# A change to a kernel

A Trainium2 kernel in Tile for eight cores. Each change is traced through the code before it is run; then its result is given, and at the end why.

## The inputs

From the reference program:

~~~python
D_MODEL = 1024
BATCH = 1
SEQ = 1024
DEPTH = 1
NSA_HEADS = 8
NSA_KV_GROUPS = 2
NSA_HEAD_DIM = 64
NSA_REP = NSA_HEADS // NSA_KV_GROUPS
NSA_BRANCHES = 3
CMP_STRIDE = 16
CMP_BLOCK = 2 * CMP_STRIDE
CMP_HIDDEN = 2 * NSA_HEAD_DIM
SLC_BLOCK = 64
SLC_TOPK = 8
WINDOW = 512
Q_BLOCK = 128
RET_HEADS = 4
RET_HEAD_DIM = 128
RET_CHUNK = 128
N_BRANCH = 2
BRANCH_WIDTH = NSA_HEADS * NSA_HEAD_DIM
D_FF = -(-8 * D_MODEL // (3 * 256)) * 256
EPS = 1e-6
NEG_INF = -1e9
FORCE_BONUS = 1e4
Q_W = NSA_HEADS * NSA_HEAD_DIM
KV_W = NSA_BRANCHES * 2 * NSA_KV_GROUPS * NSA_HEAD_DIM
NSA_GATE_W = NSA_HEADS * NSA_BRANCHES
RET_W = 4 * RET_HEADS * RET_HEAD_DIM
MERGE_W = N_BRANCH * D_MODEL
N_IN = Q_W + KV_W + NSA_GATE_W + RET_W + MERGE_W
kernel_name = 'hybrid_nsa_retention_block'
_drawn_inputs = setup_float32
def setup_float32(seed: int = 0) -> dict:
    key = jax.random.key(0)
    ks = jax.random.split(key, 16)
    f32 = jnp.float32
    def nrm(k, shape, scale):
        return jax.random.normal(k, shape, f32) * scale
    def gain(k, shape):
        return 1.0 + 0.01 * jax.random.normal(k, shape, f32)
    L, dh = DEPTH, NSA_HEAD_DIM
    return {
        'x': jax.random.normal(ks[0], (BATCH, SEQ, D_MODEL), f32),
        'norm1_g': gain(ks[1], (L, D_MODEL)),
        'w_in': nrm(ks[2], (L, D_MODEL, N_IN), D_MODEL ** -0.5),
        'nsa_q_norm': gain(ks[3], (L, dh)),
        'nsa_k_norm': gain(ks[4], (L, NSA_BRANCHES, dh)),
        'cmp_pe': nrm(ks[5], (L, 2, CMP_BLOCK, dh), 0.1),
        'cmp_w1': nrm(ks[6], (L, 2, CMP_BLOCK, dh, CMP_HIDDEN), (CMP_BLOCK * dh) ** -0.5),
        'cmp_w2': nrm(ks[7], (L, 2, CMP_HIDDEN, dh), CMP_HIDDEN ** -0.5),
        'ret_gn_g': gain(ks[8], (L, RET_HEADS, RET_HEAD_DIM)),
        'w_branch': nrm(ks[9], (L, N_BRANCH, BRANCH_WIDTH, D_MODEL), BRANCH_WIDTH ** -0.5),
        'w_out': nrm(ks[10], (L, D_MODEL, D_MODEL), D_MODEL ** -0.5),
        'norm2_g': gain(ks[11], (L, D_MODEL)),
        'ffn_w_gate': nrm(ks[12], (L, D_MODEL, D_FF), D_MODEL ** -0.5),
        'ffn_w_up': nrm(ks[13], (L, D_MODEL, D_FF), D_MODEL ** -0.5),
        'ffn_w_down': nrm(ks[14], (L, D_FF, D_MODEL), D_FF ** -0.5),
    }
def setup_float32(seed=0):
    import zlib
    import numpy as np
    out = dict(_drawn_inputs(seed))
    spreads = {}
    factors = {'norm1_g': 6.837,
     'nsa_q_norm': 8.0,
     'nsa_k_norm': 8.0,
     'cmp_pe': 3.299,
     'ret_gn_g': 8.0,
     'norm2_g': 8.0}
    for name, (base, spread) in spreads.items():
        noise = np.random.default_rng([zlib.crc32(name.encode()), seed]).standard_normal(out[name].shape)
        drawn = base * np.exp(spread * noise) if base else spread * noise
        out[name] = jnp.asarray(drawn.astype(out[name].dtype))
    for name, factor in factors.items():
        out[name] = (out[name] * factor).astype(out[name].dtype)
    return out
def setup_inputs():
    return {k: jnp.asarray(v).astype(jnp.bfloat16) for k, v in setup_float32(0).items()}
~~~

## The kernel

This version passes the check below. Parts that the changes do not touch are left out, as marked.

~~~python
import numpy as np
import ml_dtypes
import concourse.bass as bass
from concourse import mybir
BF = mybir.dt.bfloat16
F32 = mybir.dt.float32
AF = mybir.ActivationFunctionType
OP = mybir.AluOpType
AX = mybir.AxisListType
NEG = -1e9
EPS = 1e-6
def input_shard_spec():
    return {"x": (None, ("core_a", "core_b", "hbm"), None)}
def _tables():
    bf = ml_dtypes.bfloat16
    p = np.arange(128)
    h2, i = p // 64, p % 64
    cf, cb, qa = [], [], []
    for pid in range(8):
        g, j, r = pid // 4, pid % 4, pid // 2
        gam = 1.0 - 2.0 ** (-5.0 - r)
        F = [np.stack([np.full(128, gam ** 128.0), (h2 == 0) * 1.0, (h2 == 1) * 1.0], 1)]
        B = []
        s = np.arange(4)
        n = np.arange(63)
# ... lines 26 to 32 stand in the diff
        bon = np.where(jb > cur, NEG, np.where(forced, 1e4, 0.0))
# ... lines 34 to 39 stand in the diff
        diag = np.where(kk[None, :] <= q[:, None], 0.0, NEG)
        lo = np.where(kk[None, :] > q[:, None], 0.0, NEG)
        B += [diag, lo]
        for m in (diag, lo):
            mt = m.T.reshape(2, 128, 128)
            B.append(mt.transpose(1, 0, 2)[:, :, 0:64].reshape(128, 128))
        B.append(np.broadcast_to(gam ** (p + 1.0), (128, 128)))
        A = np.zeros((128, 4, 2, 32))
        for hp in range(2):
            A[:, :, hp, 0] = A[:, :, hp, 1] = (2.0 ** -(4.0 * g + 2 * h2 + hp + 1))[:, None]
        B.append(A[:, 0].reshape(128, 64))
        cb.append(np.concatenate(B, 1))
        qa.append(A.transpose(3, 1, 2, 0).reshape(32, 1024))
# ... lines 53 to 56 left out
    ce = 16 * np.arange(64) + 31
    ka[0, 1024:], ka[1, 1024:] = 128 * (ce // 128), ce % 128
# ... lines 59 to 64 left out
    cp = np.concatenate([np.eye(128), ov], 1)
    return (np.stack(cf).astype(np.float32), np.stack(cb).astype(bf), np.stack(qa).astype(bf), ka.astype(bf), cp.astype(bf), kd.astype(np.float32))
def kernel(tc, ins, outs):
    from contextlib import ExitStack
    nc = tc.nc
    V, S, G, T = nc.vector, nc.scalar, nc.gpsimd, nc.tensor
# ... lines 71 to 78 left out
    cpd = nc.inline_tensor(cp_np, name="cpd")
    kdd = nc.inline_tensor(kd_np, name="kdd")
    NP = cp_np.shape[1]
    NF, NB = cf_np.shape[2], cb_np.shape[2]
    groups = [list(range(8))]
    win = ins["w_in"][0].rearrange("(k p) n -> p k n", p=128)
    es = ExitStack()
    with es:
        cst = es.enter_context(tc.sbuf_pool(name="cst", bufs=1, side="left"))
        per = es.enter_context(tc.sbuf_pool(name="per", bufs=1, side="right", reuse_waits="tile"))
        ps = es.enter_context(tc.psum_pool(name="ps", bufs=1))
        S.preload_act_table_set("natural_log_exp_and_others")
# ... lines 91 to 98 stand in the diff
        def wdma(out, in_):
            n = out.shape[1] // 2
            for h in range(2):
                sdma(out[:, h * n:(h + 1) * n], in_[:, h * n:(h + 1) * n])
        rings = [(per, "w8", 9)]
        def w8(shape):
            p_, tag, n = rings[-1]
            return p_.tile(shape, BF, name=tag, tag=tag, bufs=n)
        def bank(tag="S"):
            return ps.tile([128, 512], F32, name=tag, tag=tag, bufs=2)
        def bankb(tag="tr"):
            return ps.tile([128, 1024], BF, name=tag, tag=tag, bufs=1)
        def bank1(tag="acc"):
            return ps.tile([128, 512], F32, name=tag, tag=tag, bufs=1)
        rab = cst.tile([128, 8, 32], F32, name="rab")
        rq = cst.tile([128, 8, 256], BF, name="rq")
        KT = [cst.tile([96, 1024], BF, name=f"KT{b}") for b in range(2)]
        vaug = cst.tile([128, 8, 194], BF, name="vaug")
        rret = cst.tile([128, 8, 512], BF, name="rret")
        rr = cst.tile([128, 8, 128], BF, name="rr")
        ry = cst.tile([128, 8, 128], BF, name="ry")
        KTr = [KT[b][0:64, :].rearrange("p (r f) -> p r f", r=8) for b in range(2)]
        es2 = ExitStack()
        cc = es2.enter_context(tc.collective(replica_groups=groups, shared_outs=[rab[:], rq[:], KTr[0], KTr[1], vaug[:], rret[:], rr[:], ry[:]], sems=7))
# ... lines 123 to 126 left out
        at_ = attp.__enter__()
        early = tc.sbuf_pool(name="early", bufs=1, side="right")
        ep = early.__enter__()
        g1B = ep.tile([128, 1024], BF, name="g1B")
        sdma(g1B[:], ins["norm1_g"][0].partition_broadcast(128))
        cbp = cst.tile([128, NP], BF, name="cbp")
        ld(out=cbp[:], in_=cpd[:, :])
        def wcols(c0, n):
            t_ = w8([128, 8, n])
            if n > 256:
                wdma(t_[:], win[:, :, c0:c0 + n])
            else:
                sdma(t_[:], win[:, :, c0:c0 + n])
            return t_
# ... lines 141 to 143 left out
        ld(out=gq[:, 0:1], in_=ins["nsa_q_norm"][0].rearrange("(d o) -> d o", o=1))
        ld(out=gq[:, 1:4], in_=ins["nsa_k_norm"][0].rearrange("b d -> d b"))
        wzg = ep.tile([128, 8, 24], BF, name="wzg")
        ld(out=wzg[:], in_=win[:, :, 1280:1304])
        wc = wcols(512, 256)
        pe = ep.tile([32, 2, 64], BF, name="pe")
        ld(out=pe[:], in_=ins["cmp_pe"][0].rearrange("v l d -> l v d"))
        w1 = w8([128, 32, 128])
        for kv in range(2):
            for lh in range(2):
                sdma(w1[kv * 64:(kv + 1) * 64, lh * 16:(lh + 1) * 16], ins["cmp_w1"][0, kv].rearrange("l d f -> d l f")[:, lh * 16:(lh + 1) * 16])
        QT = [at_.tile([96, 4, 2, 2, 64], BF, name=f"QT{b}") for b in range(2)]
        KC = at_.tile([96, 64], BF, name="KC")
        for b in (1, 0):
            ld(out=KT[b][64:96, :], in_=kad[:, 0:1024])
        ld(out=KC[64:96, :], in_=kad[:, 1024:1088])
        ld(out=QT[1][64:96].rearrange("p a b c d -> p (a b c d)"), in_=qad[ds(pid, 1), :, :].rearrange("o p c -> p (o c)"))
        cb = at_.tile([128, NB], BF, name="cb")
        sdma(cb[:], cbd[ds(pid, 1), :, :].rearrange("o p c -> p (o c)"))
        w2 = at_.tile([128, 2, 64], BF, name="w2")
        ld(out=w2[:], in_=ins["cmp_w2"][0].rearrange("v f d -> f v d"))
        kdec = cst.tile([128, 4], F32, name="kdec")
# ... lines 166 to 209 stand in the diff
        eps = cst.tile([128, 1], F32, name="eps")
        V.memset(eps[:], EPS)
        oned = cst.tile([128, 128], BF, name="oned")
        V.memset(oned[:], 1.0 / 128)
        qm = ep.tile([128, 8, 256], BF, name="qm")
        vmt = ep.tile([128, 8, 194], BF, name="vm")
        vm = vmt[:, :, 0:130].rearrange("p s (b d) -> p s b d", b=2)
        G.memset(vmt[:], 1.0)
        rm = ep.tile([128, 8, 4, 128], BF, name="rm")
        G.memset(rm[:, :, 2:4, :], 0.0)
        def rs_(t_):
            S.activation(t_, t_, AF.Ln, bias=eps[0:t_.shape[0], :])
            S.activation(t_, t_, AF.Exp, scale=-0.5)
        es.enter_context(tc.manual_schedule(engines={mybir.EngineType.PE, mybir.EngineType.Activation, mybir.EngineType.DVE, mybir.EngineType.Pool}))
        ss = cst.tile([128, 1], F32, name="ss")
        h = ep.tile([128, 1024], BF, name="h")
        S.activation(h[:], x_t[:], AF.Square, scale=1.0 / 32, accum_out=ss[:])
        rs_(ss[:])
        hT = cst.tile([128, 8, 128], BF, name="hT")
        tp = bankb()
        for n in range(2):
            hs = slice(n * 512, (n + 1) * 512)
            V.scalar_tensor_tensor(h[:, hs], x_t[:, hs], ss[:], g1B[:, hs], OP.mult, OP.mult)
        for k in range(8):
            T.transpose(tp[:, k * 128:(k + 1) * 128], h[:, k * 128:(k + 1) * 128], ident)
        for n in range(2):
            V.tensor_copy(hT[:, n * 4:n * 4 + 4].rearrange("p a b -> p (a b)"), tp[:, n * 512:(n + 1) * 512])
        def rowproj(w, n, tag="Z"):
            pt = bank(tag)
            for k in range(8):
                T.matmul(pt[:, 0:n], lhsT=hT[:, k], rhs=w[:, k, 0:n], start=(k == 0), stop=(k == 7))
            return pt
        def colproj(pt, w, c):
            for k in range(8):
                T.matmul(pt[:, c * 128:(c + 1) * 128], lhsT=w[:, k, c * 128:(c + 1) * 128], rhs=hT[:, k], start=(k == 0), stop=(k == 7))
# ... lines 245 to 250 stand in the diff
        qsm = ep.tile([128, 8], F32, name="qsm")
        qh = ep.tile([128, 8, 64], BF, name="qh")
        S.activation(qsq[:], pqv, AF.Square, scale=0.125)
        V.tensor_reduce(qsm[:], qsq[:], AX.X, OP.add)
        rs_(qsm[:])
        pkvb = rowproj(wkv, 512)
        for n in range(2):
            V.tensor_tensor(qh[:, n * 4:n * 4 + 4], pqv[:, n * 4:n * 4 + 4], qsm[:, n * 4:n * 4 + 4].unsqueeze(2).to_broadcast([128, 4, 64]), OP.mult)
        pkv = pkvb[:].rearrange("p (b v g d) -> p b v g d", b=2, v=2, g=2)
        kh = ep.tile([128, 2, 2, 64], BF, name="kh")
        ksq = ep.tile([128, 2, 2, 64], F32, name="ksq")
        ksm = ep.tile([128, 2, 2], F32, name="ksm")
# ... lines 263 to 295 stand in the diff
                    V.tensor_scalar(km[:, b, gg * 4:(gg + 1) * 4, :], src, kg[:, b + 1:b + 2], None, OP.mult)
        nk = 0
# ... lines 298 to 331 stand in the diff
                    c = part * 16
                    T.matmul(pts[kv][:, c:c + 16], lhsT=w1[kv * 64:(kv + 1) * 64, part * 16 + l, :], rhs=kvp[kv * 64:(kv + 1) * 64, part, :, l], start=(l == 0), stop=(l == 15))
        hab = ep.tile([128, 8, 4, 8], F32, name="hab")
# ... lines 335 to 343 stand in the diff
                pt = bank("Z")
                for c in range(4):
                    colproj(pt, wr[n], c)
                src = pt[:].rearrange("p (r c) -> p r c", r=4)
                for hf in range(2):
                    if n == 0:
                        S.copy(rmv[:, :, hf, 0, :], src)
                    else:
                        S.mul(rmv[:, :, hf, 1, :], src, 128.0 ** -0.5)
            else:
                pt = rowproj(wr[2], 512)
                src = pt[:].rearrange("p (r h c) -> p r h c", r=4, h=2)
                for hf in range(2):
                    cs_ = slice(hf * 64, (hf + 1) * 64)
                    S.copy(rmv[:, :, hf, 2, cs_], src[:, :, hf, :])
                for hf in range(2):
                    cs_ = slice(hf * 64, (hf + 1) * 64)
                    V.tensor_tensor(rmv[:, :, hf, 3, cs_], src[:, :, hf, :], kdec[:].unsqueeze(2).to_broadcast([128, 4, 64]), OP.mult)
                inc = cc.remote_dma_broadcast_einops(rret[:], rm[:].rearrange("p s a c -> p s (a c)"), remote_sem=cc.sems[4], rearrange=a2a)
# ... lines 363 to 388 stand in the diff
        gav = vaug[:].rearrange("p (s b) f -> p s b f", b=2)[:, :, ds((pid // 2) % 2, 1), :]
        def gates():
            sgD = at_.tile([128, 4, 2, 64], BF, name="sgD")
            V.tensor_copy(sgD[64:76], gav[64:76, :, :, 130:194].to_broadcast([12, 4, 2, 64]))
            tg = bankb()
            for s in range(4):
                T.transpose(tg[:, s * 12:(s + 1) * 12], sgD[64:76, s].rearrange("p a i -> p (a i)"), ident[64:76, 64:76])
# ... lines 396 to 414 stand in the diff
            hv = hid0[:].rearrange("p (v a) n -> p v a n", a=2)
            V.tensor_tensor(hid[:], hv[:, :, 0, 0:63], hv[:, :, 1, 1:64], OP.add)
            ge = at_.tile([128, 2, 63], F32, name="ge")
            V.tensor_tensor(ge[:], hid[:], hid[:], OP.mult)
# ... lines 419 to 484 stand in the diff
                for hp in range(2):
                    a = s * 2 + hp
                    T.matmul(pOc[:, a * 64:(a + 1) * 64], lhsT=PTc[0:63, s, hp], rhs=VC[0:63, :], start=True, stop=True)
            yc_ = at_.tile([128, 4, 2, 64], F32, name="yc_")
            V.tensor_tensor(yc_[:], pOc[:].rearrange("p (s h d) -> p s h d", s=4, h=2), gt[:, :, :, 0:1].to_broadcast([128, 4, 2, 64]), OP.mult)
            G.tensor_tensor(ya[:], ya[:], yc_[:], OP.add)
        def aug_write(b, s0, s1):
            tA = bankb()
            for s in range(s0, s1):
                for hp in range(2):
                    c = (s * 2 + hp) * 128
                    T.transpose(tA[64:96, c:c + 128], A[:, b, s, hp, :], ident)
            S.copy(QT[b][64:96, s0:s1].rearrange("p a b c d -> p (a b c d)"), tA[64:96, s0 * 256:s1 * 256])
        yT = cst.tile([128, 8, 128], BF, name="yT")
# ... lines 499 to 503 left out
        def max_group(b, s, m):
            kq = kgroups(b, s)[m]
            K = 83 if b == 0 else 67
            pt = bank("S")
# ... lines 508 to 513 left out
        def att_aug(b, s):
            V.tensor_reduce(A[:, b, s, :, 2], pm[:, b, s, :, 0:len(kgroups(b, s))], AX.X, OP.max, negate=True)
            aug_write(b, s, s + 1)
        PTs = {}
        def exp_group(b, s, m):
# ... lines 519 to 522 left out
            pt = bank("T")
# ... lines 524 to 529 left out
        def att_pv(b, s):
            kgs = kgroups(b, s)
            PT = PTs[b, s]
            po = bank1()
            for hp in range(2):
                for m, kq in enumerate(kgs):
                    for kt in range(2):
                        T.matmul(po[:, hp * 65:(hp + 1) * 65], lhsT=PT[:, m, kt, hp * 128:(hp + 1) * 128], rhs=vaug[:, kq * 2 + kt, b * 65:(b + 1) * 65],
                                 start=(m == 0 and kt == 0), stop=(m == len(kgs) - 1 and kt == 1))
            pov = po[:, 0:130].rearrange("p (h d) -> p h d", h=2)
            cd = at_.tile([128, 2], F32, name="cd", tag="cd", bufs=2)
            V.reciprocal(cd[:], pov[:, :, 64])
            V.tensor_tensor(cd[:], cd[:], gt[:, s, :, b + 1], OP.mult)
            if b == 1:
                V.tensor_tensor(ya[:, s], pov[:, :, 0:64], cd[:].unsqueeze(2).to_broadcast([128, 2, 64]), OP.mult)
            else:
                for hp in range(2):
                    V.scalar_tensor_tensor(ya[:, s, hp], pov[:, hp, 0:64], cd[:, hp:hp + 1], ya[:, s, hp], OP.mult, OP.add)
        def zipped(a, b):
            na, nb = (len(kgroups(*a)) if a else 0), (len(kgroups(*b)) if b else 0)
            for m in range(max(na, nb)):
                if m < na:
                    max_group(*a, m)
                if m < nb:
                    exp_group(*b, m)
        def att_fin(s):
            yb = at_.tile([128, 128], BF, name="yb", tag="yb", bufs=2)
            V.tensor_copy(yb[:], ya[:, s].rearrange("p h d -> p (h d)"))
            ty = bankb()
            T.transpose(ty[:, 0:128], yb[:], ident)
            V.tensor_copy(yT[:, 2 * s:2 * s + 2, :], ty[:, 0:128].unsqueeze(1).to_broadcast([128, 2, 128]))
        rv4 = rret[:].rearrange("p r (a c) -> p r a c", a=4)
        oT = cst.tile([128, 8, 128], BF, name="oT")
        st = at_.tile([128, 8, 128], F32, name="st")
        stb = at_.tile([128, 8, 128], BF, name="stb")
# ... lines 565 to 585 stand in the diff
            pt = bank("Z")
            for c in range(4):
                T.matmul(pt[:, c * 128:(c + 1) * 128], lhsT=rv4[:, n * 4 + c, 1, :], rhs=rv4[:, n * 4 + c, 0, :], start=True, stop=True)
            at = at_.tile([128, 4, 128], BF, name="at", tag="at", bufs=2)
            V.tensor_tensor(at[:], pt[:].rearrange("p (c i) -> p c i", c=4), DT.unsqueeze(1).to_broadcast([128, 4, 128]), OP.mult)
            ret_at.append(at)
        def ret4(n):
            po = bank("Z")
            for c in range(4):
                ch = n * 4 + c
                if ch > 0:
                    T.matmul(po[:, c * 128:(c + 1) * 128], lhsT=stb[:, ch], rhs=qdT[:, ch], start=True, stop=False)
                T.matmul(po[:, c * 128:(c + 1) * 128], lhsT=rv4[:, ch, 2, :], rhs=ret_at[n][:, c], start=(ch == 0), stop=True)
            S.copy(oT[:, n * 4:(n + 1) * 4].rearrange("p a b -> p (a b)"), po[:])
            if n == 1:
                inc = cc.remote_dma_broadcast_einops(rr[:], oT[:], remote_sem=cc.sems[5], rearrange=a2a)
                cc.wait_inc(cc.sems[5], inc, acquire=[rr[:]])
        yr = cst.tile([128, 4, 128], BF, name="yr")
        yrf = yr[:].rearrange("p a b -> p (a b)")
        yc = cst.tile([128, 512], F32, name="yc")
        yR = cst.tile([128, 4, 128], BF, name="yR")
        def gn1():
            rv = rr[:].rearrange("p (r h) f -> p r h f", h=2)
            V.tensor_tensor(yr[:], rv[:, :, 0], rv[:, :, 1], OP.add)
            pmu = bank("Z")
            T.matmul(pmu[:], lhsT=oned[:], rhs=yrf, start=True, stop=True)
            V.tensor_tensor(yc[:], yrf, pmu[:], OP.subtract)
        def gn2():
            ysq = at_.tile([128, 512], BF, name="ysq")
            S.activation(ysq[:], yc[:], AF.Square)
            pv = bank("Z")
            T.matmul(pv[:], lhsT=oned[:], rhs=ysq[:], start=True, stop=True)
            yrs = at_.tile([128, 512], F32, name="yrs")
            S.activation(yrs[:], pv[:], AF.Ln, bias=eps[:])
            S.activation(yrs[:], yrs[:], AF.Exp, scale=-0.5)
            V.tensor_tensor(yc[:], yc[:], yrs[:], OP.mult)
            V.tensor_tensor(yR[:].rearrange("p a b -> p (a b)"), yc[:], sgr[:].rearrange("p a b -> p (a b)"), OP.mult)
        def free_early():
            early.__exit__(None, None, None)
            er = es.enter_context(tc.sbuf_pool(name="er", bufs=1, side="right", reuse_waits="tile"))
            rings.append((er, "w8b", 3))
# ... lines 627 to 691 stand in the diff
        fdn = []
        def load_dn(b):
            t_ = w8([128, 4, 1024]) if b < 5 else lp.tile([128, 2, 1024], BF, name="fd5")
            wdma(t_[:, 0:len_(b)], ffd[2][:, b * 4:b * 4 + len_(b), :])
            fdn.append(t_)
        for b in range(2):
            load_dn(b)
        rings.append(rings[0])
        for n in range(6 + 3, 12):
            load_gu(n)
        rings.pop()
        load_dn(2)
        load_dn(3)
        rings.append(rings[0])
        load_dn(4)
        rings.pop()
        load_dn(5)
        mx = lp.tile([128, 8, 128], BF, name="mx")
        def branch(br, n):
            u = bank("S" if br else "T")
# ... lines 712 to 728 left out
        for n in range(2):
            pt = bank("Z")
# ... lines 731 to 752 left out
        for b in range(6):
            nch = len_(b)
            W = nch * 128
# ... lines 756 to 765 left out
        every = [per.tile([128, 8, 512], BF, name="w8", tag="w8", bufs=9) for n in range(2)]
# ... lines 767 to 781 left out
~~~

## The check

Each version is built for the chip and then run in the instruction-level simulator with its race detector on. The run must end, and the outputs must be finite and agree with the reference within bounds. A version can fail by a data race, a semaphore race, a deadlock, NaN or inf, wrong values, a read of memory that it has not written, or a refusal by the build. The simulator fills memory that was never written with NaN and refuses most reads of bytes that still belong to an earlier tile. Tile gives a tile its slot at its first write; tiles of one tag take their slots in the order in which the code first writes them, while other ready work may be reordered; a deadlock over slots is found when the kernel is built. The race detector takes semaphore waits and drains, with what follows from them, as order. Queue order serves between TensorE's matmuls and transposes, except in the row-tile case below; on another engine it does not order a compute instruction's write after an earlier compute instruction's read, whatever the distance. It also counts as data races, when nothing orders them, two engines on one PSUM bank and 32-partition quadrant, reads included; two matmuls from different row tiles of one tiling mode into one bank and quadrant; and two Pool instructions in which different Q7 cores both read or both write the same 16 partitions, the cores being counted from each operand's start partition. A wait on an engine's compute instruction covers its earlier compute instructions. Most reads of SBUF or PSUM bytes last written under another tensor's name are refused, padding included.

## Change 1, to the kernel above

~~~diff
--- before.py
+++ after.py
@@ -26,7 +26,6 @@
         t = 256 * s[None, :] + 64 * j + i[:, None]
         ok = ((16 * n[None, None, :] + 31) <= t[:, :, None]).reshape(128, 252)
         B.append(np.where(ok, 0.0, NEG))
-        B.append(ok * 1.0)
         jb = np.arange(16)[None, None, :]
         cur = (4 * s + j)[None, :, None]
         forced = (jb == 0) | (jb == cur) | (jb == cur - 1)
@@ -34,6 +33,8 @@
         F.append(np.broadcast_to(bon, (128, 4, 16)).reshape(128, 64))
         rel = p[None, :] - p[:, None]
         F.append(np.where(rel >= 0, gam ** np.maximum(rel, 0.0), 0.0))
+        F.append(ok.reshape(128, 4, 63).any(2) * 1.0)
+        F.append((i[:, None] == i[None, :]) * 1.0)
         cf.append(np.concatenate(F, 1))
         kk = np.arange(256)
         q = 64 * j + i
@@ -91,8 +92,11 @@
         ld = nc.sync.dma_start
         stream = []
         Sync = mybir.DependencyInfo(mybir.DependencyClass.Sync, mybir.DependencyReason.DATA)
+        gate = []
         def sdma(out, in_):
             ins_ = ld(out=out, in_=in_)
+            if gate:
+                tc.add_manual_dep(ins_.ins, gate.pop().ins.name, Sync, reason="send first")
             if len(stream) >= 3:
                 tc.add_manual_dep(ins_.ins, stream[-3].ins.name, Sync, reason="pace")
             stream.append(ins_)
@@ -166,44 +170,18 @@
         ld(out=kdec[:], in_=kdd[:, :])
         cf = at_.tile([128, NF], F32, name="cf")
         ld(out=cf[:], in_=cfd[ds(pid, 1), :, :].rearrange("o p c -> p (o c)"))
-        wr = [wcols(1304 + n * 512, 512) for n in range(3)]
         gn = cst.tile([128, 4], BF, name="gn")
         ld(out=gn[:], in_=ins["ret_gn_g"][0].rearrange("r e -> e r"))
-        zw = [wcols(2840 + n * 512, 512) for n in range(5)]
-        wbr = []
-        for n in (1, 0):
-            t_ = w8([128, 4, 1024])
-            wdma(t_[:], ins["w_branch"][0, n].rearrange("(k p) d -> p k d", p=128))
-            wbr.insert(0, t_)
-        wo = []
-        for n in range(2):
-            t_ = w8([128, 4, 1024])
-            wdma(t_[:], ins["w_out"][0].rearrange("(k p) d -> p k d", p=128)[:, n * 4:(n + 1) * 4, :])
-            wo.append(t_)
-        g2B = cst.tile([128, 1024], BF, name="g2B")
-        ld(out=g2B[:], in_=ins["norm2_g"][0].partition_broadcast(128))
-        ffd = [ins["ffn_w_gate"][0].rearrange("(k p) n -> p k n", p=128), ins["ffn_w_up"][0].rearrange("(k p) n -> p k n", p=128),
-               ins["ffn_w_down"][0].rearrange("(k p) n -> p k n", p=128)]
-        def len_(b):
-            return 4 if b < 5 else 2
-        fgu = []
-        def load_gu(n):
-            b, i = n // 2, n % 2
-            W = len_(b) * 128
-            t_ = w8([128, 8, 512])
-            wdma(t_[:, :, 0:W], ffd[i][:, :, b * 512:b * 512 + W])
-            fgu.append(t_)
-        for n in range(6):
-            load_gu(n)
         gC, hm0, hm1 = (cf[:, c:c + 1] for c in range(3))
         bonus = cf[:, 3:67].rearrange("p (s j) -> p s j", s=4)
         DT = cf[:, 67:195]
         cmask = cb[:, 0:252].rearrange("p (s n) -> p s n", s=4)
-        cval = cb[:, 252:504].rearrange("p (s n) -> p s n", s=4)
-        mrow = [cb[:, 504:760], cb[:, 760:1016]]
-        mT = [cb[:, 1016 + m * 128:1144 + m * 128].rearrange("p (k i) -> p k i", k=2) for m in range(2)]
-        qdB = cb[:, 1272:1400]
-        Ainit = cb[:, 1400:1464]
+        mrow = [cb[:, 252:508], cb[:, 508:764]]
+        mT = [cb[:, 764 + m * 128:892 + m * 128].rearrange("p (k i) -> p k i", k=2) for m in range(2)]
+        qdB = cb[:, 1020:1148]
+        Ainit = cb[:, 1148:1212]
+        rowok = cf[:, 195:199]
+        fold = cf[:, 199:327]
         ident = cbp[:, 0:128]
         one = cst.tile([128, 1], F32, name="one")
         V.memset(one[:], 1.0)
@@ -245,6 +223,7 @@
         kg = cst.tile([64, 3], F32, name="kg")
         V.tensor_scalar(kg[:], gq[:, 1:4], 0.125, None, OP.mult)
         V.tensor_tensor(kg[:], kg[:], gq[:, 0:1].to_broadcast([64, 3]), OP.mult)
+        wr = [wcols(1304, 512)]
         pq = rowproj(wq, 512)
         qsq = ep.tile([128, 8, 64], F32, name="qsq")
         pqv = pq[:].rearrange("p (h d) -> p h d", d=64)
@@ -263,33 +242,34 @@
         S.activation(ksq[:], pkv[:, :, 0], AF.Square, scale=0.125)
         V.tensor_reduce(ksm[:], ksq[:], AX.X, OP.add)
         rs_(ksm[:])
-        tq = bankb()
+        tqs = [bank(t_)[:].bitcast(BF) for t_ in ("S", "S")]
         for gg in range(2):
             for hp in range(2):
                 for h2 in range(2):
-                    c = gg * 4 + hp * 2 + h2
-                    T.transpose(tq[0:64, c * 128:(c + 1) * 128], qh[:, gg * 4 + h2 * 2 + hp, :], ident)
+                    c = hp * 2 + h2
+                    T.transpose(tqs[gg][0:64, c * 128:(c + 1) * 128], qh[:, gg * 4 + h2 * 2 + hp, :], ident)
         qmv = qm[:].rearrange("p (g a b) (h i) -> p g a b h i", g=2, a=2, h=4)
-        tqv = tq[:].rearrange("p (g h b i) -> p g h b i", g=2, h=4, b=2)
-        for gg in range(2):
-            for jl in range(2):
-                (V.tensor_copy if gg else S.copy)(qmv[0:64, gg, :, jl], tqv[0:64, gg, :, jl, :].unsqueeze(1).to_broadcast([64, 2, 4, 64]))
+        for jl in range(2):
+            for gg in (1, 0):
+                src = tqs[gg][0:64, 0:512].rearrange("p (h b i) -> p h b i", h=4, b=2)
+                (V.tensor_copy if gg else S.copy)(qmv[0:64, gg, :, jl], src[:, :, jl, :].unsqueeze(1).to_broadcast([64, 2, 4, 64]))
         n2 = cc.remote_dma_broadcast_einops(rq[0:64], qm[0:64], remote_sem=cc.sems[0], rearrange=a2a)
         cc.wait_inc(cc.sems[0], n2, acquire=[rq[0:64]])
+        pc_ = bank("Z")
+        for gg in range(2):
+            for kv in range(2):
+                for k in range(8):
+                    T.matmul(pc_[kv * 64:(kv + 1) * 64, gg * 128:(gg + 1) * 128], lhsT=wc[:, k, kv * 128 + gg * 64:kv * 128 + gg * 64 + 64], rhs=hT[:, k], start=(k == 0), stop=(k == 7))
         V.tensor_tensor(kh[:], pkv[:, :, 0], ksm[:].unsqueeze(3).to_broadcast([128, 2, 2, 64]), OP.mult)
+        tks = [bank("T")[:].bitcast(BF) for b in range(2)]
+        for gg in range(2):
+            for b in (1, 0):
+                T.transpose(tks[b][0:64, gg * 128:(gg + 1) * 128], kh[:, b, gg, :], ident)
         pzg = rowproj(wzg, 24, "S")
-        tk = bank("T")[:].bitcast(BF)
-        for b in (1, 0):
-            for gg in range(2):
-                c = (b * 2 + gg) * 128
-                T.transpose(tk[0:64, c:c + 128], kh[:, b, gg, :], ident)
-        sg = ep.tile([128, 24], F32, name="sg")
-        V.tensor_scalar(sg[:], pzg[:, 0:24], -1.0, 80.0, OP.mult, OP.min)
-        S.activation(sg[:], sg[:], AF.Exp)
         km = ep.tile([64, 2, 8, 128], BF, name="km")
         for gg in range(2):
             for b in (1, 0):
-                src = tk[0:64, (b * 2 + gg) * 128:(b * 2 + gg + 1) * 128].unsqueeze(1).to_broadcast([64, 4, 128])
+                src = tks[b][0:64, gg * 128:(gg + 1) * 128].unsqueeze(1).to_broadcast([64, 4, 128])
                 if b:
                     S.activation(km[:, b, gg * 4:(gg + 1) * 4, :], src, AF.Copy, scale=kg[:, b + 1:b + 2])
                 else:
@@ -298,34 +278,32 @@
         for b in (1, 0):
             nk += cc.remote_dma_broadcast_einops(KTr[b], km[:, b], remote_sem=cc.sems[1], rearrange=a2a)
         cc.wait_inc(cc.sems[1], nk, acquire=[KTr[0], KTr[1]])
+        sg = ep.tile([128, 24], F32, name="sg")
+        V.tensor_scalar(sg[:], pzg[:, 0:24], -1.0, 80.0, OP.mult, OP.min)
+        S.activation(sg[:], sg[:], AF.Exp)
+        tpe = bankb()
+        for kv in range(2):
+            T.transpose(tpe[kv * 64:(kv + 1) * 64, 0:32], pe[:, kv, :], ident[0:32, 0:32])
+        peT = ep.tile([128, 32], F32, name="peT")
+        V.tensor_copy(peT[:], tpe[:, 0:32])
         V.tensor_scalar(sg[:], sg[:], 1.0, None, OP.add)
         sgb = ep.tile([128, 24], BF, name="sgb")
         with nc.allow_low_precision("gates"):
             V.reciprocal(sgb[:], sg[:])
+        tg = bankb()
+        for gg in range(2):
+            T.transpose(tg[64:76, gg * 128:(gg + 1) * 128], sgb[:, gg * 12:(gg + 1) * 12], ident)
+        kvp = ep.tile([128, 2, 16, 16], BF, name="kvp")
+        for part in range(2):
+            V.tensor_tensor(kvp[:, part], pc_[:, 0:256].rearrange("p (c l) -> p c l", l=16), peT[:, part * 16:(part + 1) * 16].unsqueeze(1).to_broadcast([128, 16, 16]), OP.add)
         for gg in range(2):
             S.copy(vm[:, gg * 4:(gg + 1) * 4, :, 0:64], pkv[:, :, 1, gg, :].unsqueeze(1).to_broadcast([128, 4, 2, 64]))
-        tg = bank("T")[:].bitcast(BF)
-        for gg in range(2):
-            T.transpose(tg[64:76, gg * 128:(gg + 1) * 128], sgb[:, gg * 12:(gg + 1) * 12], ident)
         vmv = vmt[:].rearrange("p (g a b) f -> p g a b f", g=2, a=2)
         for gg in range(2):
             V.tensor_copy(vmv[64:76, gg, :, :, 130:194], tg[64:76, gg * 128:gg * 128 + 128].rearrange("p (b i) -> p b i", b=2).unsqueeze(1).to_broadcast([12, 2, 2, 64]))
         nv = cc.remote_dma_broadcast_einops(vaug[:], vmt[:], remote_sem=cc.sems[2], rearrange=a2a)
         cc.wait_inc(cc.sems[2], nv, acquire=[vaug[:]])
-        pt = bank("Z")
-        for gg in range(2):
-            for kv in range(2):
-                for k in range(8):
-                    T.matmul(pt[kv * 64:(kv + 1) * 64, gg * 128:(gg + 1) * 128], lhsT=wc[:, k, kv * 128 + gg * 64:kv * 128 + gg * 64 + 64], rhs=hT[:, k], start=(k == 0), stop=(k == 7))
-        tpe = bankb()
-        for kv in range(2):
-            T.transpose(tpe[kv * 64:(kv + 1) * 64, 0:32], pe[:, kv, :], ident[0:32, 0:32])
-        peT = ep.tile([128, 32], F32, name="peT")
-        V.tensor_copy(peT[:], tpe[:, 0:32])
-        kvp = ep.tile([128, 2, 16, 16], BF, name="kvp")
-        for part in range(2):
-            V.tensor_tensor(kvp[:, part], pt[:, 0:256].rearrange("p (c l) -> p c l", l=16), peT[:, part * 16:(part + 1) * 16].unsqueeze(1).to_broadcast([128, 16, 16]), OP.add)
-        pts = [bank("S"), bank("S")]
+        pts = [bank("T"), bank("S")]
         for kv in range(2):
             for part in range(2):
                 for l in range(16):
@@ -335,9 +313,37 @@
         for kv in range(2):
             pv_ = pts[kv][:, 0:32].rearrange("p (a g c) -> p a g c", a=2, g=2)
             for gg in range(2):
-                V.tensor_copy(hab[:, gg * 4:(gg + 1) * 4, kv * 2:kv * 2 + 2], pv_[:, :, gg, :].unsqueeze(1).to_broadcast([128, 4, 2, 8]))
+                S.copy(hab[:, gg * 4:(gg + 1) * 4, kv * 2:kv * 2 + 2], pv_[:, :, gg, :].unsqueeze(1).to_broadcast([128, 4, 2, 8]))
         n1 = cc.remote_dma_broadcast_einops(rab[:], hab[:].rearrange("p s a c -> p s (a c)"), remote_sem=cc.sems[3], rearrange=a2a)
         cc.wait_inc(cc.sems[3], n1, acquire=[rab[:]])
+        gate.append(cc.last_trigger)
+        wr += [wcols(1304 + n * 512, 512) for n in (1, 2)]
+        zw = [wcols(2840 + n * 512, 512) for n in range(5)]
+        wbr = []
+        for n in (1, 0):
+            t_ = w8([128, 4, 1024])
+            wdma(t_[:], ins["w_branch"][0, n].rearrange("(k p) d -> p k d", p=128))
+            wbr.insert(0, t_)
+        wo = []
+        for n in range(2):
+            t_ = w8([128, 4, 1024])
+            wdma(t_[:], ins["w_out"][0].rearrange("(k p) d -> p k d", p=128)[:, n * 4:(n + 1) * 4, :])
+            wo.append(t_)
+        g2B = cst.tile([128, 1024], BF, name="g2B")
+        ld(out=g2B[:], in_=ins["norm2_g"][0].partition_broadcast(128))
+        ffd = [ins["ffn_w_gate"][0].rearrange("(k p) n -> p k n", p=128), ins["ffn_w_up"][0].rearrange("(k p) n -> p k n", p=128),
+               ins["ffn_w_down"][0].rearrange("(k p) n -> p k n", p=128)]
+        def len_(b):
+            return 4 if b < 5 else 2
+        fgu = []
+        def load_gu(n):
+            b, i = n // 2, n % 2
+            W = len_(b) * 128
+            t_ = w8([128, 8, 512])
+            wdma(t_[:, :, 0:W], ffd[i][:, :, b * 512:b * 512 + W])
+            fgu.append(t_)
+        for n in range(6):
+            load_gu(n)
         rmv = rm[:].rearrange("p (r h) a c -> p r h a c", h=2)
         def ret_proj(n):
             if n < 2:
@@ -363,26 +369,29 @@
                 cc.wait_inc(cc.sems[4], inc, acquire=[rret[:]])
         gz = cst.tile([128, 16, 128], BF, name="gz")
         sgr = cst.tile([128, 4, 128], F32, name="sgr")
-        def zm_proj(n):
+        zcs = {}
+        def zm_a(n):
             pt = bank("Z")
             for c in range(4):
                 colproj(pt, zw[n], c)
-            zc = at_.tile([128, 512], F32, name="zc", tag="zc", bufs=1)
+            zcs[n] = zc = at_.tile([128, 512], F32, name="zc", tag="zc", bufs=2)
             V.tensor_scalar(zc[:], pt[:], -43.0, None, OP.max)
-            ze = at_.tile([128, 512], F32, name="ze", tag="ze", bufs=2)
+        def zm_b(n):
+            zc = zcs[n]
+            ze = at_.tile([128, 512], F32, name="ze", tag="ze", bufs=1)
             S.activation(ze[:], zc[:], AF.Exp, scale=-1.0)
             S.activation(ze[:], ze[:], AF.Ln, bias=one[:])
             if n == 0:
                 S.activation(ze[:], ze[:], AF.Exp, scale=-1.0)
-                V.tensor_tensor(ze[:], zc[:], ze[:], OP.mult)
-                V.tensor_tensor(sgr[:], ze[:].rearrange("p (r c) -> p r c", r=4), gn[:].unsqueeze(2).to_broadcast([128, 4, 128]), OP.mult)
+                G.tensor_tensor(ze[:], zc[:], ze[:], OP.mult)
+                G.tensor_tensor(sgr[:], ze[:].rearrange("p (r c) -> p r c", r=4), gn[:].unsqueeze(2).to_broadcast([128, 4, 128]), OP.mult)
             else:
                 S.activation(gz[:, (n - 1) * 4:n * 4].rearrange("p a b -> p (a b)"), ze[:], AF.Exp, scale=-1.0)
         A = at_.tile([128, 2, 4, 2, 32], BF, name="A")
         gt = at_.tile([128, 4, 2, 3], F32, name="gt")
         gtv = gt[:].rearrange("p s a b -> p s (a b)")
         rqv = rq[:].rearrange("p (s b) f -> p s b f", b=2)[:, :, ds((pid // 2) % 2, 1), :]
-        for b in (1, 0):
+        def qt_copy(b):
             V.tensor_copy(QT[b][0:64].rearrange("p s a b i -> p s (a b i)"), rqv[0:64].rearrange("p s o f -> p s (o f)"))
         for b in (1, 0):
             V.tensor_copy(A[:, b].rearrange("p s h c -> p s (h c)"), Ainit.unsqueeze(1).to_broadcast([128, 4, 64]))
@@ -396,19 +405,16 @@
             sgv = tg[:, 0:48].rearrange("p (s h c) -> p s h c", s=4, h=2)
             V.tensor_scalar(gtv, sgv[:, :, 0, :], hm0, None, OP.mult)
             V.scalar_tensor_tensor(gtv, sgv[:, :, 1, :], hm1, gtv, OP.mult, OP.add)
-        ovf_t = cst.tile([64, 16], F32, name="ovf_t")
-        V.tensor_copy(ovf_t[0:63, :], cbp[0:63, 128:144])
-        ovf = ovf_t[0:63, :]
+        ovb = cbp[0:63, 128:144]
         ya = at_.tile([128, 4, 2, 64], F32, name="ya")
         VC = at_.tile([64, 64], BF, name="VC")
         cm = at_.tile([128, 8], F32, name="cm")
         ce = at_.tile([128, 504], F32, name="ce")
-        ce4 = ce[:].rearrange("p (s h n) -> p s h n", s=4, h=2)
         cev = ce[:].rearrange("p (a n) -> p a n", a=8)
         PTc = at_.tile([64, 4, 2, 2, 64], BF, name="PTc")
-        psm = at_.tile([64, 4, 64], F32, name="psm")
         imp = at_.tile([128, 4, 16], F32, name="imp")
-        def cmp1():
+        cs_ = {}
+        def cmp1a():
             hid0 = at_.tile([128, 4, 64], F32, name="hid0")
             V.tensor_copy(hid0[:].rearrange("p a (r c) -> p a r c", r=8), rab[:].rearrange("p r (a c) -> p a r c", a=4))
             hid = at_.tile([128, 2, 63], F32, name="hid")
@@ -419,66 +425,78 @@
             V.tensor_scalar(ge[:], ge[:], 0.044715, 1.0, OP.mult, OP.add)
             V.tensor_tensor(ge[:], ge[:], hid[:], OP.mult)
             V.tensor_scalar(ge[:], ge[:], -2.0 * 0.7978845608028654, 43.0, OP.mult, OP.min)
+            cs_["hid"], cs_["ge"] = hid, ge
+        def cmp1b():
+            ge = cs_["ge"]
             S.activation(ge[:], ge[:], AF.Exp)
             S.activation(ge[:], ge[:], AF.Ln, bias=one[:])
             S.activation(ge[:], ge[:], AF.Exp, scale=-1.0)
+        def cmp1c():
             hg = at_.tile([128, 2, 63], BF, name="hg")
-            V.tensor_tensor(hg[:], hid[:], ge[:], OP.mult)
-            return hg
-        def cmp2(hg):
-            pc = bank("T")
+            V.tensor_tensor(hg[:], cs_["hid"][:], cs_["ge"][:], OP.mult)
+            pc = bank1()
             for kv in range(2):
                 T.matmul(pc[0:63, kv * 64:(kv + 1) * 64], lhsT=hg[:, kv, :], rhs=w2[:, kv, :], start=True, stop=True)
+            cs_["pc"] = pc
+        def cmp2a():
+            pc = cs_["pc"]
             kcs = at_.tile([64, 1], F32, name="kcs")
             kcj = at_.tile([64, 64], F32, name="kcj")
             S.activation(kcj[0:63, :], pc[0:63, 0:64], AF.Square, scale=0.125, accum_out=kcs[0:63, :])
             rs_(kcs[0:63, :])
             kch = at_.tile([64, 64], BF, name="kch")
             V.tensor_scalar(kch[0:63, :], pc[0:63, 0:64], kcs[0:63, :], None, OP.mult)
-            S.copy(VC[0:63, :], pc[0:63, 64:128])
-            return kch
-        def cmp3(kch):
+            V.tensor_copy(VC[0:63, :], pc[0:63, 64:128])
+            cs_["kch"] = kch
+        def cmp3():
             tkc = bankb()
-            T.transpose(tkc[0:64, 0:63], kch[0:63, :], ident[0:63, 0:63])
+            T.transpose(tkc[0:64, 0:63], cs_["kch"][0:63, :], ident[0:63, 0:63])
             V.tensor_scalar(KC[0:64, 0:63], tkc[0:64, 0:63], kg[:, 0:1], None, OP.mult)
-        def cmp4():
+        def cmp4a():
             pS = bank("T")
             for s in range(4):
                 for hp in range(2):
                     c = (s * 2 + hp) * 63
-                    T.matmul(pS[:, c:c + 63], lhsT=QT[1][0:66, s, hp], rhs=KC[0:66, 0:63], start=True, stop=True)
-            V.tensor_tensor(ce4, pS[:, 0:504].rearrange("p (s h n) -> p s h n", s=4, h=2), cmask.unsqueeze(2).to_broadcast([128, 4, 2, 63]), OP.add)
-            V.tensor_reduce(cm[:], cev, AX.X, OP.max)
-            V.tensor_tensor(cev, cev, cm[:].unsqueeze(2).to_broadcast([128, 8, 63]), OP.subtract)
+                    T.matmul(pS[:, c:c + 63], lhsT=QT[1][0:66, s, hp], rhs=KC[0:66, 0:63], start=True, stop=False)
+                    T.matmul(pS[:, c:c + 63], lhsT=ident, rhs=cmask[:, s], start=False, stop=True)
+            pSv = pS[:, 0:504].rearrange("p (a n) -> p a n", a=8)
+            V.tensor_reduce(cm[:], pSv, AX.X, OP.max)
+            V.tensor_tensor(cev, pSv, cm[:].unsqueeze(2).to_broadcast([128, 8, 63]), OP.subtract)
+        def cmp4b():
             S.activation(ce[:], ce[:], AF.Exp)
+        def cmp4c():
             V.tensor_reduce(cm[:], cev, AX.X, OP.add)
             V.reciprocal(cm[:], cm[:])
-            V.tensor_tensor(ce4, ce4, cval.unsqueeze(2).to_broadcast([128, 4, 2, 63]), OP.mult)
+            V.tensor_tensor(cm[:].rearrange("p (s h) -> p s h", s=4), cm[:].rearrange("p (s h) -> p s h", s=4), rowok.unsqueeze(2).to_broadcast([128, 4, 2]), OP.mult)
             cp = at_.tile([128, 8, 64], BF, name="cp")
             V.tensor_tensor(cp[:, :, 0:63], cev, cm[:].unsqueeze(2).to_broadcast([128, 8, 63]), OP.mult)
-            return cp
-        def cmp5(cp):
-            tP = bankb()
-            for a in range(8):
-                T.transpose(tP[0:63, a * 128:(a + 1) * 128], cp[:, a, 0:63], ident)
-            V.tensor_reduce(psm[0:63], tP[0:63, :].rearrange("p (s h i) -> p s i h", s=4, h=4), AX.X, OP.add)
-            S.copy(PTc[0:63].rearrange("p a b c d -> p (a b c d)"), tP[0:63, :])
-            psd = at_.tile([64, 4, 2, 64], F32, name="psd")
-            V.tensor_copy(psd[0:63], psm[0:63].unsqueeze(2).to_broadcast([63, 4, 2, 64]))
-            return psd
-        def cmp6(psd):
-            pI = bank("T")
+            cs_["cp"] = cp
+        def cmp5():
+            tPs = [bankb(), bank("Z")[:].bitcast(BF)]
+            for n in range(2):
+                for a in range(4):
+                    T.transpose(tPs[n][0:63, a * 128:(a + 1) * 128], cs_["cp"][:, n * 4 + a, 0:63], ident)
+            for n in range(2):
+                (S.copy if n else V.tensor_copy)(PTc[0:63, 2 * n:2 * n + 2].rearrange("p a b c d -> p (a b c d)"), tPs[n][0:63, 0:512])
+        def cmp6a():
+            pI = bank("Z")
             for s in range(4):
-                T.matmul(pI[:, s * 16:(s + 1) * 16], lhsT=psd[0:63, s].rearrange("p a i -> p (a i)"), rhs=ovf, start=True, stop=True)
-            V.tensor_tensor(imp[:], pI[:, 0:64].rearrange("p (s j) -> p s j", s=4), bonus, OP.add)
+                for hp in range(2):
+                    T.matmul(pI[:, s * 16:(s + 1) * 16], lhsT=PTc[0:63, s, hp], rhs=ovb, start=(hp == 0), stop=(hp == 1))
+            i1 = at_.tile([128, 64], F32, name="i1")
+            V.tensor_copy(i1[:], pI[:, 0:64])
+            cs_["pI"] = pI
+            T.matmul(pI[:, 64:128], lhsT=fold, rhs=i1[:], start=True, stop=True)
+        def cmp6b():
+            V.tensor_tensor(imp[:], cs_["pI"][:, 64:128].rearrange("p (s j) -> p s j", s=4), bonus, OP.add)
             t8 = at_.tile([128, 4, 8], F32, name="t8")
             irep = at_.tile([128, 4, 16], F32, name="irep")
             for s in range(4):
                 V.max(out=t8[:, s], in_=imp[:, s])
+            for s in range(4):
                 V.match_replace(out=irep[:, s], in_to_replace=t8[:, s], in_values=imp[:, s], imm_value=-3e38)
             V.tensor_tensor(imp[:], imp[:], irep[:], OP.is_equal)
-            for hp in range(2):
-                V.tensor_scalar(A[:, 0, :, hp, 3:19], imp[:], NEG, None, OP.mult)
+            V.tensor_scalar(A[:, 0, :, :, 3:19], imp[:].unsqueeze(2).to_broadcast([128, 4, 2, 16]), NEG, None, OP.mult)
         def cmp7():
             pOc = bank("T")
             for s in range(4):
@@ -565,21 +583,25 @@
         qdT = at_.tile([128, 8, 128], BF, name="qdT")
         kr = at_.tile([128, 8, 128], BF, name="kr")
         def ret1():
-            V.tensor_tensor(qdT[:], rv4[:, :, 0, :], qdB.unsqueeze(1).to_broadcast([128, 8, 128]), OP.mult)
+            G.tensor_tensor(qdT[:], rv4[:, :, 0, :], qdB.unsqueeze(1).to_broadcast([128, 8, 128]), OP.mult)
             tk = bankb()
             for c in range(8):
                 T.transpose(tk[:, c * 128:(c + 1) * 128], rv4[:, c, 1, :], ident)
             S.copy(kr[:].rearrange("p a b -> p (a b)"), tk[:])
-        def ret2():
+        rst = []
+        def ret2a():
+            for n in range(2):
+                pt = bank("Z")
+                rst.append(pt)
+                for c in range(n * 4, min(n * 4 + 4, 7)):
+                    T.matmul(pt[:, (c % 4) * 128:(c % 4 + 1) * 128], lhsT=kr[:, c], rhs=rv4[:, c, 3, :], start=True, stop=True)
+        def ret2b():
             for c in range(7):
-                if c % 4 == 0:
-                    pt = bank("Z")
-                cc_ = slice((c % 4) * 128, (c % 4 + 1) * 128)
-                T.matmul(pt[:, cc_], lhsT=kr[:, c], rhs=rv4[:, c, 3, :], start=True, stop=True)
+                src = rst[c // 4][:, (c % 4) * 128:(c % 4 + 1) * 128]
                 if c == 0:
-                    V.tensor_copy(st[:, 1], pt[:, cc_])
+                    V.tensor_copy(st[:, 1], src)
                 else:
-                    V.scalar_tensor_tensor(st[:, c + 1], st[:, c], gC, pt[:, cc_], OP.mult, OP.add)
+                    V.scalar_tensor_tensor(st[:, c + 1], st[:, c], gC, src, OP.mult, OP.add)
             G.tensor_copy(stb[:, 1:8], st[:, 1:8])
         ret_at = []
         def ret3(n):
@@ -627,65 +649,104 @@
             for n in range(6, 9):
                 load_gu(n)
         w, c = 1, 0
-        zipped((w, 0), None)
-        zipped((w, 1), None)
-        att_aug(w, 0)
+        M, E, P, Au, F = max_group, exp_group, att_pv, att_aug, att_fin
+        V.tensor_copy(A[:, 1].rearrange("p s h c -> p s (h c)"), Ainit.unsqueeze(1).to_broadcast([128, 4, 64]))
+        qt_copy(1)
+        M(w, 0, 0)
+        M(w, 1, 0)
+        M(w, 1, 1)
+        Au(w, 0)
         gates()
-        zipped((w, 2), (w, 0))
-        att_aug(w, 1)
-        hg = cmp1()
+        M(w, 2, 0)
+        cmp1a()
+        cmp1b()
+        E(w, 0, 0)
+        M(w, 2, 1)
+        Au(w, 1)
+        cmp1c()
+        M(w, 2, 2)
+        cmp2a()
+        E(w, 1, 0)
+        E(w, 1, 1)
+        cmp3()
+        Au(w, 2)
+        P(w, 0)
+        cmp4a()
         ret_proj(0)
-        zipped((w, 3), (w, 1))
-        att_pv(w, 0)
-        att_aug(w, 2)
-        kch = cmp2(hg)
-        zipped(None, (w, 2))
-        cmp3(kch)
-        att_pv(w, 1)
+        M(w, 3, 0)
+        cmp4b()
+        E(w, 2, 0)
+        qt_copy(0)
+        V.tensor_copy(A[:, 0].rearrange("p s h c -> p s (h c)"), Ainit.unsqueeze(1).to_broadcast([128, 4, 64]))
+        cmp4c()
+        E(w, 2, 1)
+        M(w, 3, 1)
+        E(w, 2, 2)
+        cmp5()
+        M(w, 3, 2)
         ret_proj(1)
-        att_aug(w, 3)
-        cp = cmp4()
+        cmp6a()
+        Au(w, 3)
+        P(w, 1)
+        cmp6b()
+        E(w, 3, 0)
+        E(w, 3, 1)
         ret_proj(2)
         free_early()
-        zipped(None, (w, 3))
-        att_pv(w, 2)
-        psd = cmp5(cp)
-        zm_proj(0)
-        cmp6(psd)
-        att_pv(w, 3)
+        P(w, 2)
+        aug_write(0, 3, 4)
+        E(w, 3, 2)
+        for m in range(4):
+            M(c, 3, m)
         cmp7()
-        aug_write(0, 0, 4)
-        zm_proj(1)
-        zipped((c, 3), None)
+        zm_a(0)
+        P(w, 3)
+        aug_write(0, 0, 3)
+        Au(c, 3)
+        zm_b(0)
+        for m in range(3):
+            M(c, 2, m)
+            E(c, 3, m)
+        zm_a(1)
+        E(c, 3, 3)
+        Au(c, 2)
+        zm_b(1)
         ret1()
-        att_aug(c, 3)
-        zipped((c, 2), (c, 3))
-        ret2()
-        att_aug(c, 2)
-        att_pv(c, 3)
-        zipped((c, 1), (c, 2))
+        P(c, 3)
+        M(c, 1, 0)
+        E(c, 2, 0)
+        M(c, 1, 1)
+        E(c, 2, 1)
+        ret2a()
+        E(c, 2, 2)
+        Au(c, 1)
+        ret2b()
+        M(c, 0, 0)
         ret3(0)
-        att_aug(c, 1)
-        att_pv(c, 2)
+        E(c, 1, 0)
+        P(c, 2)
+        E(c, 1, 1)
         ret3(1)
-        zipped((c, 0), (c, 1))
+        Au(c, 0)
+        F(3)
         ret4(0)
-        att_fin(3)
+        E(c, 0, 0)
         ret4(1)
-        att_aug(c, 0)
-        att_pv(c, 1)
-        att_fin(2)
-        zipped(None, (c, 0))
-        zm_proj(2)
-        att_fin(1)
-        att_pv(c, 0)
-        zm_proj(3)
-        att_fin(0)
+        P(c, 1)
+        F(2)
+        zm_a(2)
+        P(c, 0)
+        F(1)
+        F(0)
         inc = cc.remote_dma_broadcast_einops(ry[:], yT[:], remote_sem=cc.sems[6], rearrange=a2a)
         cc.wait_inc(cc.sems[6], inc, acquire=[ry[:]])
+        zm_b(2)
+        zm_a(3)
         gn1()
-        zm_proj(4)
+        zm_a(4)
+        zm_b(3)
         gn2()
+        zm_b(4)
         attp.__exit__(None, None, None)
         lp = es.enter_context(tc.sbuf_pool(name="late", bufs=1, side="left", reuse_waits="tile"))
         rings.append((lp, "w8c", 4))
~~~

### Trace

1. Hunks in order.
   - Tables: `cval` leaves `cb`; `rowok` (4 columns) and `fold` (128) join `cf`.
   - `sdma` gains `gate`.
   - The weight loads after `wr[0]` move behind the `hab` send; `cb` slices are renumbered.
   - `wr[0]` loads before `pq`.
   - q transposes go to two "S" banks, k transposes to two "T" banks, and `pc_` moves earlier in "Z".
   - The gate, `tpe` and `tg` block is reordered; `pts` becomes "T" plus "S"; `hab` copies go to ScalarE.
   - `zm_proj` splits into `zm_a`/`zm_b` (`zc` 2 buffers, `ze` 1), with two products on Pool. `qt_copy` becomes a function.
   - `cmp1`, `cmp2`, `cmp4` and `cmp6` are split; the mask becomes a matmul; importance goes through `fold`.
   - `ret1` multiplies on Pool; `ret2` splits.
   - The main sequence is rewritten as `M/E/P/Au/F` calls.

2. Do the table offsets match? `cf` holds 3 + 64 = 67 columns, `DT` 67:195, `rowok` 195:199, `fold` 199:327. `cb` holds 252, then 2×256 to 764, 2×128 to 1020, 128 to 1148, 64 to 1212. Both agree with the slices. Space in `at_`: `cf` +528 B, `cb` −504 B, `zc`/`ze` cancel, `psm` −1024, `psd` −2048, `i1` +256. It shrinks.

3. Loads: does the ring order of `w8` tiles change? It stays `wr` 3, `zw` 5, `wbr` 2, `wo` 2, gate/up 6, all from `per`. `gate.append(cc.last_trigger)` makes the first later `sdma` depend on an instruction traced earlier, in the same argument order as the pacing dependency. That dependency points backwards. What `last_trigger` holds is not printed.

4. Projection section, banks. `tqs` takes both "S" slots; `pzg` is the third "S" tile and waits on the `qmv` copies, which are earlier in program order. `tks` takes both "T" slots, read by the `km` copies before `pts[0]`. `pc_` follows `pq` and `pkvb` in "Z"; `pq` was last read by `qh`. ScalarE and VectorE read different banks in both pairs, so no collision rises there. `pts[0]` and `pts[1]` use row tiles 0 and 64 but lie in different banks. `tpe` is read into `peT` before `tg` takes the single "tr" slot.

5. `cmp4a`: each 63-column slice gets a `start=True` matmul (K=66) and at once `lhsT=ident, rhs=cmask[:, s]` (K=128) with `start=False`. The Trainium skill's PSUM page says `first_mm` clears bits over the bank and written quadrants, not data. A later slice's start can therefore clear an earlier slice's bits, but that slice is already complete. Both K values need the full row extent, so no two row tiles meet. Rows without any valid block sit near −1e9, give a finite exp sum of at least 1, and are zeroed by `rowok`.

6. `cmp5`/`cmp6a`: `PTc[0:63, 2n:2n+2]` receives four heads from `tPs[n]`; a = s·2 + hp, so the layout is right. ScalarE and VectorE read different banks. `pI[:, 0:64]` accumulates two K=63 matmuls per s, each group closed before the next starts. The `fold` matmul (K=128) waits for `i1`, so it follows both the matmuls and VectorE's read of that bank. `fold` sums rows i and 64+i, the old h2 sum. `pI` is last read in `cmp6b`, before the Z tile two later (`zm_a(0)`).

7. The remaining split pieces. `pc` in "acc" is read in `cmp2a` before `P(w, 0)` takes the slot. `rst` holds both Z slots until `ret2b`, and `ret3(0)` comes after. `zc`: `zm_a(2)` and `zm_a(3)` are live across `zm_b(2)`, and `zm_a(4)` comes once `zc` 2 is released. `ze` is single, with every reader traced before its next write. The Pool products use SBUF operands starting at partition 0, so the cores own the same partitions throughout.

8. Attention groups. Window: M has 1, 2, 3, 3 groups for s = 0..3, E the same; compressed-selection: 4, 3, 2, 1 for s = 3..0. Every `Au` follows its last M and precedes its first E. `QT[0][64:96]` for s=3 is written by `aug_write(0, 3, 4)` before `M(c, 3, m)`, and s=0..2 by `aug_write(0, 0, 3)` before `M(c, 2, m)`; both follow `cmp6b`. The number of `PT` buffers stands in omitted lines, so it is not judged.

9. The accumulator `ya` has three kinds of writer. For b=1, `att_pv` overwrites: `V.tensor_tensor(ya[:, s], pov[:, :, 0:64], ...)`. For b=0 it adds. `cmp7` ends with `G.tensor_tensor(ya[:], ya[:], yc_[:], OP.add)` over all four s. Does every `P(w, s)` still come before `cmp7()`? In the old sequence `att_pv(w, 3)` stood before `cmp7()`. In the new one: `P(w, 0)` after `Au(w, 2)`, `P(w, 1)` after `Au(w, 3)`, `P(w, 2)` after `free_early()`, then `aug_write(0, 3, 4)`, `E(w, 3, 2)`, four `M(c, 3, m)`, `cmp7()`, `zm_a(0)`, and only then `P(w, 3)`.

10. Following that by hand: at `cmp7`, `ya[:, 0]`, `ya[:, 1]` and `ya[:, 2]` have been written. `ya[:, 3]`, the last 128 of 512 fp32 per partition, has no writer: the declaration `ya = at_.tile([128, 4, 2, 64], F32, name="ya")` carries no memset, and no other printed line before `cmp7` writes it. Could the scheduler carry `P(w, 3)` ahead? No: VectorE and Pool are under `manual_schedule`, and the traced read precedes the traced write, so the dependency is write-after-read and makes `P(w, 3)` wait for the Pool add.

11. Consequences. The Pool add reads the unwritten quarter of `ya`, filled with NaN, on every core. Then `P(w, 3)` overwrites `ya[:, 3]` with the window branch alone; the NaN would be erased, but the compressed contribution for s=3 is lost. Even without the uninitialised read the output would be wrong for those 256 rows.

12. Weighing: tables, banks, slots and the new matmuls close. The certain fault is the order of `cmp7()` and `P(w, 3)`. It is met first as a read of never-written bytes of `ya[:, 3]` by the Pool add. NaN on the way is another name for the same event, and wrong values would follow only if that read were let through. The forecast is a failure by a read of unwritten memory.

Verdict before the run: it reads memory that it has not written, or goes out of bounds (chance of passing: 4 in 100).

### Result

The version read memory that it had not written, or went out of bounds.

~~~text
concourse.bass_interp.WorkerFailure: Worker process crashed during simulation: 1 (exit code 1), 2 (exit code 1), 3 (exit code 1), 4 (exit code 1), 5 (exit code 1), 6 (exit code 1), 7 (exit code 1), 8 (exit code 1)
Worker 1 raised RuntimeError: Attempt to read data for sbuf tensor ya_471 (id: 77) accessed memory that's partially uninitialized
(The other workers' errors are in this exception's `raised`, and on stderr.)
~~~

## Trying a fix

Steps 9 to 11 found this fault: `ya_471` is `ya`, and its partially uninitialized part is `ya[:, 3]`, read by the Pool add in `cmp7()`. All four window writes must precede that add, so `cmp7()` belongs after `P(w, 3)`; a memset would lose the compressed branch.

~~~diff
--- before.py
+++ after.py
@@ -699,7 +699,7 @@
         for m in range(4):
             M(c, 3, m)
-        cmp7()
         zm_a(0)
         P(w, 3)
+        cmp7()
         aug_write(0, 0, 3)
         Au(c, 3)
~~~

The window writes of all four `ya` slices now precede the Pool add, and every `P(c, s)` still follows it. No other "T" tile is taken between the old and the new place of `cmp7()`, and the "Z" and "acc" orders stay as they were, so slots and space do not change. The remaining risk is a second fault that the early stop hid, in the gated loads, the left-out lines or the numerics. Chance of passing: 79 in 100.

The patched version passed the check.

The pass confirms that, with all four window slices written first, the whole-tile add reads only written bytes and the outputs agree; the patched version was not run on a chip. The patch cures the fault. It gives up the early place of `cmp7()` ahead of `zm_a(0)` and `P(w, 3)`. The try's "a memset would lose the compressed branch" holds for `ya[:, 3]` only. The split helpers and moved loads passed together; no hunk was tested alone.

## Why change 1 failed

The rule is the check's own: most reads of never-written bytes are refused, this Pool add's among them. Tile orders accesses as traced, so a write that is traced after the read waits for it and cannot supply it.

In the original kernel `att_pv(w, 3)` stood directly before `cmp7()`, and that call order protected the add.

A chip would be harmed too (not run): by the code, `P(w, 3)` then overwrites `ya[:, 3]`, so the compressed branch's term is lost for `s = 3`, whatever the stale bytes held.

The trace in hindsight. The forecast was right. Steps 9 and 10 decided it, by listing the `P(w, s)` calls against `cmp7()` and finding no earlier writer of `ya[:, 3]`.

Step 7 is false in one place: "`zm_a(2)` and `zm_a(3)` are live across `zm_b(2)`". The code runs `zm_a(2)`, later `zm_b(2)`, then `zm_a(3)`, so only `zc` 2 is live there; the two `zc` buffers still suffice, since `zm_a(4)` follows `zm_b(2)`.

Step 3 left open what `cc.last_trigger` holds, and step 8 the `PT` buffers, whose number stands on a line not printed. The patched version keeps the code behind both, so neither fails the check.

To carry over. When a reordering moves per-slice writers past a whole-tile accumulate, list which slices are written at the moment of the accumulate; Tile keeps the traced order of accesses to the same bytes and will not bring a missing first write forward.
